# A change to a kernel

A Trainium2 kernel in raw Bass. Each change is traced through the code before it is run; then its result is given, and at the end why.

## The inputs

From the reference program:

~~~python
D_MODEL = 1024
BATCH = 1
SEQ = 256
DEPTH = 2
MEM_LEN = 256
POOL_WIDTH = D_MODEL // 2
POOL_GROUPS = 4
POOL_WINDOWS = (2, 4, 8, 16)
POOL_GROUP_IN = POOL_WIDTH // POOL_GROUPS
POOL_GROUP_OUT = D_MODEL // POOL_GROUPS
CONV_WIDTH = D_MODEL // 2
CONV_KERNEL = 31
IN_COLS = POOL_WIDTH + 2 * CONV_WIDTH + 2 * D_MODEL
N_XHEADS = 4
XHEAD_DIM = D_MODEL // N_XHEADS
D_FF = 2816
N_EXPERTS = 8
TOP_K = 2
N_DENSE = (DEPTH + 1) // 2
N_MOE = DEPTH // 2
EPS = 1e-6
kernel_name = "hybrid_pool_conformer_xattn_moe_trunk"
_drawn_inputs = setup_inputs
def setup_inputs(seed: int = 0) -> dict:
    key = jax.random.key(seed)
    ks = iter(jax.random.split(key, 32))
    f32 = jnp.float32
    def w(shape, fan_in):
        return jax.random.normal(next(ks), shape, f32) * (fan_in ** -0.5)
    def gain(shape):
        return 1.0 + 0.01 * jax.random.normal(next(ks), shape, f32)
    def bias(shape):
        return 0.01 * jax.random.normal(next(ks), shape, f32)
    return {
        "x": jax.random.normal(next(ks), (BATCH, SEQ, D_MODEL), f32),
        "mem": jax.random.normal(next(ks), (BATCH, MEM_LEN, D_MODEL), f32),
        "g_mix": gain((DEPTH, D_MODEL)),
        "w_in": w((DEPTH, D_MODEL, IN_COLS), D_MODEL),
        "w_pool": w((DEPTH, POOL_GROUPS, POOL_GROUP_IN, POOL_GROUP_OUT), POOL_GROUP_IN),
        "pool_scale": 1.0 + 0.02 * jax.random.normal(next(ks), (DEPTH, D_MODEL), f32),
        "w_dw": w((DEPTH, CONV_KERNEL, 1, CONV_WIDTH), CONV_KERNEL),
        "b_dw": bias((DEPTH, CONV_WIDTH)),
        "conv_ln_g": gain((DEPTH, CONV_WIDTH)),
        "conv_ln_b": bias((DEPTH, CONV_WIDTH)),
        "w_conv_out": w((DEPTH, CONV_WIDTH, D_MODEL), CONV_WIDTH),
        "w_mix_out": w((DEPTH, D_MODEL, D_MODEL), D_MODEL),
        "g_xattn": gain((DEPTH, D_MODEL)),
        "g_mem": gain((DEPTH, D_MODEL)),
        "w_xq": w((DEPTH, D_MODEL, D_MODEL), D_MODEL),
        "w_xkv": w((DEPTH, D_MODEL, 2 * D_MODEL), D_MODEL),
        "w_xo": w((DEPTH, D_MODEL, D_MODEL), D_MODEL),
        "g_ffn": gain((DEPTH, D_MODEL)),
        "w_ffn_gu": w((N_DENSE, D_MODEL, 2 * D_FF), D_MODEL),
        "w_ffn_down": w((N_DENSE, D_FF, D_MODEL), D_FF),
        "w_router": w((N_MOE, D_MODEL, N_EXPERTS), D_MODEL),
        "b_router": bias((N_MOE, N_EXPERTS)),
        "w_moe_gu": w((N_MOE, N_EXPERTS, D_MODEL, 2 * D_FF), D_MODEL),
        "w_moe_down": w((N_MOE, N_EXPERTS, D_FF, D_MODEL), D_FF),
        "g_final": gain((D_MODEL,)),
    }
def setup_inputs(seed=0):
    import zlib
    import numpy as np
    out = dict(_drawn_inputs(seed))
    spreads = {}
    factors = {'g_mix': 3.067,
     'conv_ln_g': 6.317,
     'conv_ln_b': 4.026,
     'g_xattn': 8.0,
     'g_mem': 8.0,
     'g_final': 185.002,
     'g_ffn': 8.0,
     'b_router': 64.0}
    for name, (base, spread) in spreads.items():
        noise = np.random.default_rng([zlib.crc32(name.encode()), seed]).standard_normal(out[name].shape)
        drawn = base * np.exp(spread * noise) if base else spread * noise
        out[name] = jnp.asarray(drawn.astype(out[name].dtype))
    for name, factor in factors.items():
        out[name] = (out[name] * factor).astype(out[name].dtype)
    return out
~~~

## The kernel

This version passes the check below. Parts that the changes do not touch are left out, as marked.

~~~python
import math
from contextlib import ExitStack
import concourse.bass as bass
from concourse import mybir
F32 = mybir.dt.float32
F32R = mybir.dt.float32r
I32 = mybir.dt.int32
ALU = mybir.AluOpType
ACT = mybir.ActivationFunctionType
X_AXIS = mybir.AxisListType.X
P = 128
EPS = 1e-6
UNIT = 2048
RING_A = 4
RING_M = 11
HL = 3
WARM = 7
WARM_UP = (11, 7)
# ... lines 19 to 26 stand in the diff
        self.of = {}
        self.before = {}
        self.last = [None] * 8
    def add(self, label, bank):
        self.used[bank] += 1
        assert label not in self.of, label
        self.of[label] = (bank, self.used[bank])
        self.before[label], self.last[bank] = self.last[bank], label
# ... lines 35 to 69 left out
def trunk(nc, x, mem, g_mix, w_in, w_pool, pool_scale, w_dw, b_dw, conv_ln_g, conv_ln_b, w_conv_out,
          w_mix_out, g_xattn, g_mem, w_xq, w_xkv, w_xo, g_ffn, w_ffn_gu, w_ffn_down, w_router,
          b_router, w_moe_gu, w_moe_down, g_final, out):
    DEPTH, D = g_mix.shape
    S = x.shape[1]
    KC = D // P
# ... lines 76 to 78 left out
    TAPS = w_dw.shape[1]
# ... lines 80 to 84 left out
    FF = w_ffn_down.shape[1]
    FB = 256
    NB = FF // FB
    NE = w_moe_gu.shape[1]
# ... lines 89 to 91 left out
    NA = len(units)
    index = {u: n for n, u in enumerate(units)}
    MW = [1024, 1024, 512, 256]
    MB = len(MW)
    assert sum(MW) == FF
    F0 = [sum(MW[:b]) for b in range(MB)]
    PIECES = [(b, h) for b in range(MB) for h in range(max(1, MW[b] // 512))]
    MP = len(PIECES)
    piece = {bh: n for n, bh in enumerate(PIECES)}
# ... lines 101 to 106 stand in the diff
    plan.add(("vec2",), 3)
    def norm_id(kind, L):
        return {"mix": (0, 4), "mem": (1, 1), "xattn": (2, 5), "ffn": (3, 6), "final": (7, 7)}[kind][L]
    def plan_norm(kind, L, at=(4, 5, 6, 7), pieces=range(4)):
        for b in pieces:
            plan.add(("norm", norm_id(kind, L), b), at[b])
# ... lines 113 to 116 left out
    for (kind, L, j) in units:
        if kind in ("a", "b"):
# ... lines 119 to 131 left out
        elif kind in ("mix", "xo") and j % 2 == 0:
# ... lines 133 to 148 left out
        if (kind, j) in (("mix", 3), ("q", 0)):
# ... lines 150 to 180 left out
    GATHER_BANK = (1, 6, 7, 4)
    for b in range(4):
        plan.add(("gather", b), GATHER_BANK[b])
    base = list(plan.used)
    per = BankPlan()
# ... lines 186 to 192 stand in the diff
        if b == 1:
            for h in range(2):
                per.add(("hT", 0, h), HT_BANK[h])
        for h in range(2):
            per.add(("u", b, h), U_BANK[h])
# ... lines 198 to 208 left out
    with ExitStack() as ctx:
        def sb(name, shape, dt=F32):
            return ctx.enter_context(nc.sbuf_tensor(name, shape, dt))
        def sem(name):
            return ctx.enter_context(nc.semaphore(name))
        bank = [ctx.enter_context(nc.psum_tensor(f"bank{b}", [P, 512], F32)) for b in range(8)]
        bank_full = [sem(f"bank_full{b}") for b in range(8)]
# ... lines 216 to 225 left out
        _, qTh, _, kTl, vl, arena = share(
# ... lines 227 to 229 left out
        raw = [arena[:, s * UNIT:(s + 1) * UNIT] for s in range(RING_M)]
        at = RING_A * UNIT
# ... lines 232 to 256 left out
        rows = gate_b[:, 0:3 * P].rearrange("p (r n) -> p r n", r=3)
        WH = sb("WH", [P, HL, UNIT], F32R)
        WL = sb("WL", [P, HL, UNIT], F32R)
        xs = sb("xs", [P, NT, D])
        xn = sb("xn", [P, NT, D])
# ... lines 262 to 268 stand in the diff
            [("ysb", [P, D], F32), ("sgm", [P, D], F32)],
            [("upper_r", [P, P], F32R), ("ones_r", [P, P], F32R)])
        hTh, hTl, early_h = share([("hTh", [P, 2, S], F32R), ("hTl", [P, 2, S], F32R)],
                                  [("early_h", [P, D], F32)])
        fin_gain = early1[:, :].rearrange("p (k n) -> p k n", k=KC)
        XH, XF = share([("XH", [P, KC, S], F32R)], [("XF", [P, KC, S], F32)])
# ... lines 275 to 285 left out
        hhm = sh[:, :, :].rearrange("p a b -> p (a b)")
# ... lines 287 to 289 left out
        ident = sb("ident", [P, P])
# ... lines 291 to 348 left out
        raw_landed = [sem(f"raw_landed{s}") for s in range(RING_M)]
        hi_ready, lo_ready, unit_used = sem("hi_ready"), sem("lo_ready"), sem("unit_used")
        x_in = [sem(f"x_in{t}") for t in range(NT)]
        mem_in_s, rows_in, router_in, grow_in, gfin_in = (sem(n) for n in (
            "mem_landed", "rows_in", "router_in", "grow_in", "gfin_in"))
        c_id0, c_id, c_one, c_iota, c_cnt0, c_cnt, c_pad, vec_ready = (sem(n) for n in (
            "const_zeroed", "const_ident", "const_ones", "const_iota", "count_iota", "count_ready",
            "pads_zero", "vec_ready"))
        c_count = sem("const_count")
        c_half, c_eps = sem("const_minus_half"), sem("const_eps")
        sq_done, var_ready, rstd_ready, xn_ready, ht_hi, ht_lo = (sem(n) for n in (
            "sq_done", "var_ready", "rstd_ready", "xn_ready", "ht_hi", "ht_lo"))
        mT_hi, mT_lo, sig_b, cu_ready, gate_ready, pu_ready = (sem(n) for n in (
            "mT_hi", "mT_lo", "sig_b", "cu_ready", "gate_ready", "pu_ready"))
        pool_step, pooled_hi, pooled_lo, zp_ready, conv_step = (sem(n) for n in (
            "pool_step", "pooled_hi", "pooled_lo", "zpool_ready", "conv_step"))
        cen_ready, csq_ready, csum, cstd, crstd, cnorm, csilu, s_hi, s_lo = (sem(n) for n in (
            "conv_centred", "conv_squared", "conv_chunks_summed", "conv_std", "conv_rstd", "conv_normed",
            "conv_silu", "s_hi", "s_lo"))
        pool_tail, gate_scaled = sem("pool_tail"), sem("gate_scaled")
        zc_ready, z_ready, z_hi, z_lo, x_add, kT_ready, v_ready, qT_ready = (sem(n) for n in (
            "zc_ready", "z_ready", "z_hi", "z_lo", "x_add", "kT_ready", "v_ready", "qT_ready"))
        k_hi, k_lo, v_hi, v_lo, q_hi, p_hi = (sem(n) for n in ("k_hi", "k_lo", "v_hi", "v_lo", "q_hi", "p_hi"))
        mx_ready, nmx_ready, p_exp, rden, p_norm, pT_ready, o_hi, o_lo = (sem(n) for n in (
            "mx_ready", "nmx_ready", "p_exp", "rden", "p_norm", "pT_ready", "o_hi", "o_lo"))
        silu_done, h_ready, hT_hi, hT_lo = (sem(n) for n in ("silu_done", "h_ready", "hT_hi", "hT_lo"))
        tab_ready, wrg_ready, xT_early, xT_late, route, ex_ready, sel_ready = (sem(n) for n in (
            "table_ready", "wrg_ready", "xT_early", "xT_late", "route", "ex_ready", "sel_ready"))
        zero_ready, rq_ready, tri_ready, top_ready, x_gained = (sem(n) for n in (
            "zero_ready", "rq_ready", "tri_ready", "top_ready", "x_gained"))
        zeros_set, xrows_zero, dispatch, xrows_out, xg_in, gate_pair = (sem(n) for n in (
            "zeros_set", "xrows_zeroed", "dispatch", "rows_dispatched", "rows_loaded",
# ... lines 381 to 396 stand in the diff
        POOL_STEPS = 2 + 3 * CC
        def full(label):
            b, k = plan.of[label]
            return bank_full[b], k
        def upto(turn, each, first):
            return turn * each + first
        def heavy(turn, each, first):
            if isinstance(turn, int) and turn <= LOOP_FROM:
                return (turn + 1) // 2 * each + first
            return turn * each + (first - LOOP_FROM // 2 * each)
# ... lines 407 to 449 left out
            return full(label) if label else (unit_used, used_at[n])
        def mthrough(i, turn):
            off, label = i // NM, moe_result(i % NM)
            if label:
# ... lines 454 to 471 stand in the diff
        views = ((pu, 0), (s1, 0), (s2, 1), (s1, 0), (s2, 1))
        part = early_h[:, 0:512].rearrange("p (c s) -> p c s", c=2)
        XN = {("mix", 0): 0, ("mem", 0): 1, ("mix", 1): 2, ("ffn", 1): 3}
        def xadd(L, stage, i):
            return 12 * L + {"mix": 0, "xo": 4, "ffn": 8}[stage] + i + 1
# ... lines 477 to 543 left out
        def wdst(kind, slot):
            r = raw[slot]
            if kind in ("a", "b", "pin", "gate", "k", "q"):
                return r.rearrange("p (k n) -> p k n", k=8)
            if kind == "wpool":
                return r[:, 0:1024].rearrange("p (g n) -> p g n", g=4)
            if kind == "gu":
                return r.rearrange("p (k s f) -> p k s f", k=4, s=2)
            if kind == "down":
                return r.rearrange("p (k n) -> p k n", k=2)
# ... lines 554 to 559 stand in the diff
        def width(n):
            return 1024 if n < NA and units[n][0] == "wpool" else UNIT
        block = ctx.enter_context(nc.Block())
        @block.sync
        def _(sp):
            sp.dma_start(xs[:, 0, :], x[0].rearrange("(t p) d -> p t d", p=P)[:, 0]).then_inc(x_in[0], 16)
            sp.dma_start(rows[0:DEPTH * KC, 0, :], g_mix.rearrange("l (k p) -> (l k) p", p=P)).then_inc(gmix_in, 16)
            sp.dma_start(wdst("a", 0)[:, 0:4], wsrc(*units[0])[:, 0:4]).then_inc(first_half, 16)
            sp.dma_start(wdst("a", 0)[:, 4:8], wsrc(*units[0])[:, 4:8]).then_inc(raw_landed[0], 16)
            sp.dma_start(wdst("b", 1), wsrc(*units[1])).then_inc(raw_landed[1], 16)
            r = DEPTH * KC
            for src in (g_xattn, g_mem, g_ffn, pool_scale, b_dw, conv_ln_g, conv_ln_b):
                v = src.rearrange("l (k p) -> (l k) p", p=P)
                sp.dma_start(rows[r:r + v.shape[0], 0, :], v).then_inc(rows_in, 16)
# ... lines 574 to 576 left out
            sp.dma_start(brow[:, :], b_router).then_inc(rows_in, 16)
            for n, (kind, L, j) in list(enumerate(units))[2:]:
                if n == 3:
                    sp.dma_start(mem_in, mem[0].rearrange("(t p) d -> p t d", p=P)).then_inc(mem_in_s, 16)
                if n >= RING_A:
                    sp.wait_ge(lo_ready, n - RING_A + 1)
                dst, src = wdst(kind, n % RING_A), wsrc(kind, L, j)
                if kind == "gu":
                    for s in range(2):
                        sp.dma_start(dst[:, :, s, :], src[:, :, s, :]).then_inc(raw_landed[n % RING_A], 16)
                else:
                    sp.dma_start(dst, src).then_inc(raw_landed[n % RING_A], 16)
            def load_expert_unit(e, i):
                kind, b, q = moe[i]
                s = i % RING_M
                if kind == "down":
                    if b < MB - 1:
                        w = w_moe_down[0].rearrange("e (b p k) n -> e b p (k n)", k=2, p=P)
                        src = w[bass.ds(e, 1), F0[b] // 256 + q].rearrange("o p n -> (o p) n")
                        sp.dma_start(raw[s], src).then_inc(raw_landed[s], 16)
                    else:
                        w = w_moe_down[0].rearrange("e (b k p) n -> e b p k n", k=2, p=P)
                        src = w[bass.ds(e, 1), F0[b] // 256 + q].rearrange("o p k n -> (o p) k n")
                        sp.dma_start(wdst("down", s), src).then_inc(raw_landed[s], 16)
                    return
                w = w_moe_gu[0].rearrange("e (k p) (s f) -> e p k s f", p=P, s=2)
                f0, fw = F0[b], MW[b]
                if kind == "gu":
                    ks = KC * 128 // fw
                    dst = raw[s].rearrange("p (k s f) -> p k s f", s=2, f=fw)
                    for h in range(2):
                        src = w[bass.ds(e, 1), :, ks * q:ks * q + ks, h, f0:f0 + fw].rearrange("o p k f -> (o p) k f")
                        sp.dma_start(dst[:, :, h, :], src).then_inc(raw_landed[s], 16)
                else:
# ... lines 611 to 616 stand in the diff
                    sp.wait_ge(lo_ready, last_dense[i] + 1)
                elif i == RING_A:
                    sp.wait_ge(s_lo, CC * DEPTH)
                    sp.wait_ge(o_lo, 4 * DEPTH)
                load_expert_unit(0, i)
            def slot_free(i, turn):
                if i < RING_M:
# ... lines 624 to 630 stand in the diff
                sp.wait_ge(g_lo, upto(turn, 2, 4))
                sp.dma_start(xg[0:count], xblock[bass.ds(e, 1), 0:count].rearrange("o p d -> (o p) d")
                             ).then_inc(xg_in, 16)
            def rows_of(turn):
                return HALF if turn in LIGHT else P
            def expert_at(i):
                return sp.value_load(order[0:1, i:i + 1], min_val=1, max_val=NE - 1)
            for i in range(RING_M, NM):
                sp.wait_ge(lo_ready, NA + i - RING_M + 1)
                load_expert_unit(0, i)
# ... lines 641 to 646 stand in the diff
                    if i == 22:
                        load_rows(turn + 1, turn, rows_of(turn + 1))
            sp.wait_ge(nit_ready, 1)
            n = sp.value_load(n_it[0:1, 0:1], min_val=NE - 1, max_val=2 * NE - 1)
            with sp.Fori(LOOP_FROM, n) as it:
# ... lines 652 to 671 stand in the diff
                m, t = divmod(r, 2)
                sp.wait_ge(out_ready, r)
                sp.dma_start(out[0].rearrange("(t p) d -> p t d", p=P)[:, t, m * 512:m * 512 + 512],
                             xn[:, t, m * 512:m * 512 + 512]).then_inc(stored, 16)
            sp.wait_ge(stored, 4 * 16)
        LANDS = {"gu": 32}
        landed = [0] * RING_M
        dense_landed = []
        for n, (kind, L, j) in enumerate(units):
            landed[n % RING_A] += LANDS.get(kind, 16)
            dense_landed.append(landed[n % RING_A])
        landed_base = list(landed)
        moe_landed, per_slot = [], [0] * RING_M
# ... lines 685 to 690 stand in the diff
            g.memset(ident[:, :], 0.0).then_inc(c_id0, 1)
            g.memset(upper, 1.0).then_inc(c_id0, 1)
            g.memset(ones, 1.0).then_inc(c_one, 1)
            pool.wait_ge(c_id0, 2)
            g.affine_select(out=ident[:, :], in_=ident[:, :], compare_op=ALU.not_equal, fill=1.0, base=0,
# ... lines 696 to 836 left out
        def _(act):
# ... lines 838 to 921 left out
            for n, (kind, L, j) in enumerate(units):
# ... lines 923 to 1072 left out
                if kind == "down" and j < NB - 2:
                    act.wait_ge(*full(("hT", L, j + 1)))
                    a.activation(hTh[:, :, :], bk(("hT", L, j + 1))[:, :].rearrange("p (c s) -> p c s", c=2),
                                 ACT.Copy).then_inc(hT_hi, 1)
                if kind == "down" and j == NB - 2:
                    act.wait_ge(*full(("hT", L, j + 1)))
                    for t in range(NT):
# ... lines 1080 to 1083 left out
                        a.activation(hTh[:, :, ts],
                                     bk(("hT", L, j + 1))[:, :].rearrange("p (c s) -> p c s", c=2)[:, :, ts],
                                     ACT.Copy).then_inc(hT_hi, 1)
# ... lines 1087 to 1089 left out
            def gather_hi(banks, at_full):
                for b in banks:
# ... lines 1092 to 1095 left out
                    ins.then_inc(g_hi, 1)
# ... lines 1097 to 1100 left out
            a.activation(cnts[:, 3:4], cnts[:, 2:3], ACT.Silu).then_inc(tab_ready, 1)
            act.sem_inc(y_out, 2)
            act.sem_inc(y_stored, 16)
            def rows_hi(b, turn, rows_full, whole, half):
                act.wait_ge(*rows_full)
                if half:
                    ins = a.activation(XF[:, 4 * b:4 * b + 2, P:P + HALF], rows_T(b, turn)[:, 0:2, 0:HALF], ACT.Copy)
                    if not whole:
                        ins.then_inc(g_hi, 1)
                    ins = a.activation(XF[:, 4 * b + 2:4 * b + 4, P:P + HALF], rows_T(b, turn)[:, 2:4, 0:HALF], ACT.Copy)
                    if not whole:
                        ins.then_inc(g_lo, 1)
# ... lines 1113 to 1141 stand in the diff
                if last:
                    return
                act.wait_ge(y_out, upto(turn, 2, 4))
                for m in range(2):
                    act.dma_start(xblock[turn, 0:HALF, m * 512:m * 512 + 512], ysb[m * HALF:m * HALF + HALF, 0:512]
                                  ).then_inc(y_stored, 16)
# ... lines 1148 to 1154 stand in the diff
                    act.wait_ge(*mfull(("g", b, h), turn))
                    act.wait_ge(h_ready, heavy(turn, MP, 2 * NB + before_block[b]))
                    w = min(MW[b], 512)
                    a.activation(sgm[:, h * 512:h * 512 + w], mbk(("g", b, h))[:, 0:w], ACT.Silu).then_inc(silu_done, 1)
                def hT_hi_m(b):
                    for h in range(max(1, MW[b] // 512)):
                        act.wait_ge(*mfull(("hT", b, h), turn))
                        w = min(MW[b], 512)
                        a.activation(hThm[:, h * 512:h * 512 + w], mbk(("hT", b, h))[:, 0:w],
                                     ACT.Copy).then_inc(hT_hi, 1)
# ... lines 1165 to 1167 left out
                for i, (kind, b, q) in enumerate(moe):
# ... lines 1169 to 1182 left out
                    if (kind, b) == ("down", MB - 1):
                        act.wait_ge(y_stored, stored_before(turn))
                        for m in range(2):
                            act.wait_ge(*mfull(("y", m), turn))
                            a.activation(ysb[:, m * 512:m * 512 + 512], bank[3 + m][:, :],
                                         ACT.Copy).then_inc(y_out, 1)
                        act.wait_ge(y_out, upto(turn, 2, 4))
# ... lines 1190 to 1214 left out
        def _(dve):
# ... lines 1216 to 1224 left out
            def lo_expert(i, half):
                if half == 0:
                    dve.wait_ge(hi_ready, NA + i + 1)
                hs = slice(half * 1024, half * 1024 + 1024)
# ... lines 1229 to 1260 left out
            def conv_taps(L, count):
                for _ in range(count):
# ... lines 1263 to 1265 left out
                    half, i = divmod(i, 2 * TAPS)
# ... lines 1267 to 1602 left out
            def gather_lo(banks, want):
                for b in banks:
                    dve.wait_ge(g_hi, want(b))
                    for c in range(2):
                        kk = 2 * b + c
# ... lines 1608 to 1623 left out
            def sort_experts(part):
# ... lines 1625 to 1627 left out
                if part == 1:
# ... lines 1629 to 1631 left out
                    v.tensor_scalar(n_it[:, 0:1], cnts[0:1, 0:1], float(NE), float(NE - 1), ALU.mult, ALU.add
                                    ).then_inc(nit_ready, 1)
# ... lines 1634 to 1643 left out
            def rows_lo(b, turn, whole, half):
                if not whole:
                    return
                dve.wait_ge(g_hi, upto(turn, 2, 4 + b + 1))
                v.tensor_tensor(XL[:, 4 * b:4 * b + 4, 0:P], rows_T(b, turn),
                                XH[:, 4 * b:4 * b + 4, 0:P].bitcast(F32), ALU.subtract).then_inc(g_lo, 1)
            def add_early(p):
                j, m = divmod(p, 2)
                t = j % NT
                ms = slice(m * 512, m * 512 + 512)
                if p == 0:
                    dve.wait_ge(early_in, 2 * NT * 16)
                if j >= NT:
                    dve.wait_ge(early_add, p - 2 * NT + 1)
# ... lines 1658 to 1670 stand in the diff
                        ins = v.tensor_scalar(PM[:, t, :].rearrange("p (r s) -> p r s", r=2),
# ... lines 1672 to 1688 stand in the diff
                    v.tensor_tensor(WL[:, (NA + i) % HL, :], raw[i % RING_M],
                                    WH[:, (NA + i) % HL, :].bitcast(F32), ALU.subtract).then_inc(lo_ready, 1)
                def hT_lo_m(b):
                    for h in range(max(1, MW[b] // 512)):
                        hs = slice(h * 512, h * 512 + min(MW[b], 512))
                        dve.wait_ge(hT_hi, heavy(turn, MP, NB + 1 + piece[b, h] + 1))
                        v.tensor_tensor(hTlm[:, hs], mbk(("hT", b, h))[:, 0:min(MW[b], 512)], hThm[:, hs].bitcast(F32),
                                        ALU.subtract).then_inc(hT_lo, 1)
                def gated(b, h, label, up):
                    hs = slice(h * 512, h * 512 + min(MW[b], 512))
                    dve.wait_ge(silu_done, heavy(turn, MP, 2 * NB + piece[b, h] + 1))
                    dve.wait_ge(*mfull(label, turn))
                    v.tensor_tensor(hhm[:, hs], sgm[:, hs], up, ALU.mult).then_inc(h_ready, 1)
# ... lines 1702 to 1755 left out
        def _(pe):
            te = nc.tensor
# ... lines 1758 to 1937 left out
            def token_major(n, kind, L, j, left_h, left_l, ready=None, between=None, router=False):
# ... lines 1939 to 1942 left out
                for t in range(NT):
# ... lines 1944 to 1946 left out
                    for k in range(4):
                        kk = 4 * kh + k
# ... lines 1949 to 1996 left out
            for n, (kind, L, j) in enumerate(units):
# ... lines 1998 to 2064 left out
                elif kind == "xo":
                    token_major(n, kind, L, j, XH, XL, j < 2 and (lambda k: (o_lo, 4 * L + k // 2 + 1)),
                                router=(L, j) == (1, 3))
                    if (L, j) == (1, 2):
                        for i in range(2):
                            ps = claim(("xT", i))
                            for t in range(NT):
                                pe.wait_ge(x_add, xadd(1, "xo", t))
                                for c in range(2):
                                    kk = 2 * i + c
# ... lines 2075 to 2079 left out
                elif kind == "gu":
# ... lines 2081 to 2084 left out
                    for t in range(NT):
# ... lines 2086 to 2088 left out
                        for k in range(4):
                            kk = 4 * (j % 2) + k
# ... lines 2091 to 2161 left out
            def gather(b):
                ps = claim(("gather", b))
                for t in range(NT):
                    pe.wait_ge(PM0_ready, t + 1)
                    for c in range(2):
                        kk = 2 * b + c
# ... lines 2168 to 2181 left out
            def rows_m(b, turn, ps):
                if isinstance(turn, int) and turn == 0:
                    pe.wait_ge(first_rows, 16)
                else:
                    pe.wait_ge(xg_in, upto(turn, 16, 0))
                for c in range(4):
                    ins = te.transpose(ps[:, c * P:c * P + P], xg[:, (4 * b + c) * P:(4 * b + c) * P + P],
                                       ident[:, :])
                return ins
            def light_tensor(turn, nth, last=False):
                def both(outs, lefts, rights, start, stop):
# ... lines 2193 to 2252 stand in the diff
                        ins.then_inc(PT_turned, 1)
            def turn_tensor(turn, first=False):
                def hT_m(b):
                    for h in range(max(1, MW[b] // 512)):
                        pe.wait_ge(h_ready, heavy(turn, MP, 2 * NB + piece[b, h] + 1))
                        ps = claim_m(("hT", b, h), turn)
                        for c in range(min(MW[b], 512) // P):
                            o = h * 512 + c // 2 * 2 * P
                            cols = hhm[:, o + c % 2:o + 2 * P:2] if b < MB - 1 else hhm[:, o + c * P:o + c * P + P]
                            ins = te.transpose(ps[:, c * P:c * P + P], cols, ident[:, :])
                        done_m(ins, ("hT", b, h))
                for i, (kind, b, q) in enumerate(moe):
                    if first and i < 4:
                        pe.wait_ge(g_lo, i + 1)
                    if first and i == 4:
                        for bb in (0, 5, 2, 3):
                            pe.wait_ge(*read(plan.last[bb]))
                    if not first and i == 0:
                        pe.wait_ge(g_lo, upto(turn, 2, 3))
                    if not first and i == 2:
                        pe.wait_ge(g_lo, upto(turn, 2, 4))
                    if kind == "down" and q % 2 == 0:
                        pe.wait_ge(hT_lo, heavy(turn, MP, NB + 1 + piece[b, q // 2] + 1))
                    pe.wait_ge(lo_ready, heavy(turn, NM, NA + i + 1))
                    wh, wl = WH[:, (NA + i) % HL, :], WL[:, (NA + i) % HL, :]
                    if kind in ("g", "u"):
# ... lines 2279 to 2282 left out
                        for k in range(2):
                            kk = 2 * q + k
# ... lines 2285 to 2292 left out
                    elif kind == "gu":
                        fw, ks = MW[b], KC * 128 // MW[b]
# ... lines 2295 to 2298 left out
                        for k in range(ks):
                            kk = ks * q + k
# ... lines 2301 to 2312 left out
                    else:
# ... lines 2314 to 2316 left out
                        for m in range(2):
                            ps = claim_m(("y", m), turn) if opens else bank[3 + m]
                            ms = slice(m * 512, m * 512 + 512)
                            for k in range(2):
                                ks = slice((2 * q + k) * P, (2 * q + k) * P + P)
# ... lines 2322 to 2369 left out
~~~

## The check

Each version is built for the chip and then run in the instruction-level simulator with its race detector on. The run must end, and the outputs must be finite and agree with the reference within bounds. A version can fail by a data race, a semaphore race, a deadlock, NaN or inf, wrong values, a read of memory that it has not written, or a refusal by the build. The simulator fills memory that was never written with NaN and refuses most reads of bytes that still belong to an earlier tile. The race detector takes semaphore waits and drains, with what follows from them, as order. Queue order serves between TensorE's matmuls and transposes, except in the row-tile case below; on another engine it does not order a compute instruction's write after an earlier compute instruction's read, whatever the distance. It also counts as data races, when nothing orders them, two engines on one PSUM bank and 32-partition quadrant, reads included; two matmuls from different row tiles of one tiling mode into one bank and quadrant; and two Pool instructions in which different Q7 cores both read or both write the same 16 partitions, the cores being counted from each operand's start partition. A wait on an engine's compute instruction covers its earlier compute instructions. Most reads of SBUF or PSUM bytes last written under another tensor's name are refused, padding included.

## Change 1, to the kernel above

~~~diff
--- before.py
+++ after.py
@@ -19,8 +19,7 @@
 HALF = P // 2
 LIGHT = (1, 3, 5, 7)
 LOOP_FROM = 6
-TURN_H = {10: 0, 18: 1, 26: 2, 30: 3}
-TURN_ROWS = {26: 0, 28: 1}
+SEGS = ((0, 512), (512, 512), (1024, 384))
 class BankPlan:
     def __init__(self):
         self.used = [0] * 8
@@ -101,6 +100,7 @@
     before_block = [sum(c < b for c, h in PIECES) for b in range(MB)]
     moe = expert_units(MW)
     NM = len(moe)
+    NS = len(SEGS)
     assert NM % RING_M == 0 and NM % HL == 0
     plan = BankPlan()
     plan.add(("vec",), 3)
@@ -186,7 +186,8 @@
     G_BANK, U_BANK, HT_BANK = (0, 5), (1, 6), (2, 7)
     ROWS_BANK = (6, 1)
     SC_BANK = (0, 5, 2, 6)
-    LIGHT_ROWS = (0, 1)
+    LIGHT_ROWS = (1, 4)
+    LIGHT_G, LIGHT_U = (0, 5, 2), (1, 6, 7)
     for b in range(2):
         for h in range(2):
             per.add(("g", b, h), G_BANK[h])
@@ -262,7 +263,7 @@
         MH, ML, hThm, hTlm, early0, early1, hTf, xT = share(
             [("MH", [P, KC * S], F32R), ("ML", [P, KC * S], F32R)],
             [("hThm", [P, D], F32R), ("hTlm", [P, D], F32R), ("early0", [P, D], F32), ("early1", [P, D], F32)],
-            [("hTf", [P, D], F32)],
+            [("hTf", [P, 2 * D], F32)],
             [("xT", [P, KC, S], F32)])
         SH, SL, ysb, sgm, upper_r, ones_r = share(
             [("SH", [P, CC, S], F32R), ("SL", [P, CC, S], F32R)],
@@ -381,16 +382,18 @@
             "gate_pair"))
         y_out, y_stored, early_go, early_in, early_add = (sem(n) for n in (
             "y_evicted", "y_stored", "early_go", "early_in", "early_added"))
-        nit_ready, cur_ready, PM_ready, PM0_ready, PT_ready, g_hi, g_lo, out_ready, stored = (
-            sem(n) for n in ("nit_ready", "cur_ready", "PM_ready", "PM0_ready", "PT_ready", "gather_hi",
+        nit_ready, PM_ready, PM0_ready, PT_ready, g_hi, g_lo, out_ready, stored = (
+            sem(n) for n in ("nit_ready", "PM_ready", "PM0_ready", "PT_ready", "gather_hi",
                              "gather_lo", "out_ready", "stored"))
         first_half, hi_half, lo_half, gmix_in, first_hi, first_lo = (sem(n) for n in (
             "first_half", "hi_half", "lo_half", "gmix_in", "first_hi", "first_lo"))
         gained, out_scaled = sem("gained"), sem("out_scaled")
         order_ready, first_rows, scatter_done = (sem(n) for n in ("order_ready", "first_rows", "scatter_done"))
-        light_used, light_g, light_u, light_y, light_silu, light_h, light_T, light_hT = (sem(n) for n in (
-            "light_unit_used", "light_g_done", "light_u_done", "light_y_done", "light_silu_done", "light_h_ready",
+        light_used, light_gu, light_y, light_silu, light_h, light_T, light_hT = (sem(n) for n in (
+            "light_part_used", "light_gu_done", "light_y_done", "light_silu_done", "light_h_ready",
             "light_hT_turned", "light_hT_ready"))
+        light_landed = [sem(f"light_landed{s}") for s in range(RING_M)]
+        LIGHT_DOWN = (0, 1, 2, 8, 4, 5, 6, 9, 3, 7, 10)
         light_rows, PT_turned = sem("light_rows_turned"), sem("PT_turned")
         ROUTE_RANK, ROUTE_DIFF, ROUTE_COUNT, ROUTE_PICK, ROUTE_SORT = 9, 12, 13, 14, 24
         DISPATCH_STEPS = 41
@@ -454,18 +457,11 @@
                 b, k = per.of[label]
                 return bank_full[b], heavy(turn, per.used[b], off * per.used[b] + base[b] + k)
             return unit_used, heavy(turn, used_per, off * used_per + used_base + moe_used[i % NM])
-        def light_result(i):
-            kind, b, q = moe[i]
-            if kind in ("g", "u") and q == 3:
-                return light_g if kind == "g" else light_u
-            if kind == "gu" and q == MW[b] // 128 - 1:
-                return light_u
-            return light_y if (kind, b) == ("down", MB - 1) else light_used
-        def light_through(i, nth):
-            s = light_result(i)
-            per_turn = [light_result(j) is s for j in range(NM)]
-            extra = {id(light_g): MB - 2}.get(id(s), 0)
-            return s, nth * (sum(per_turn) + extra) + sum(per_turn[:i + 1])
+        def light_through(stage, k, nth):
+            last = k == (10 if stage == 2 else KC - 1)
+            if last:
+                return (light_y, nth + 1) if stage == 2 else (light_gu, nth * 2 * NS + stage * NS + NS)
+            return light_used, nth * 24 + 7 * stage + k + 1
         xn_b = xn[:, :, :].rearrange("p t d -> p (t d)")
         s1 = xn_b[:, 0:W1].rearrange("p (c s) -> p c s", c=CC)
         s2 = xn_b[:, W1:W1 + W2].rearrange("p (c s) -> p c s", c=CC - 1)
@@ -554,6 +550,8 @@
             return r.rearrange("p (k n) -> p k n", k=4)
         def gathered(b):
             return bank[GATHER_BANK[b]][:, :].rearrange("p (c s) -> p c s", c=2)[:, :, 0:P]
+        def light_sg(j):
+            return (sgm[:, 0:512], sgm[:, 512:1024], hhm[:, 0:384])[j]
         def rows_T(b, turn):
             at = LIGHT_ROWS if isinstance(turn, int) and turn in LIGHT else ROWS_BANK
             return bank[at[b]][:, :].rearrange("p (c s) -> p c s", c=4)
@@ -611,6 +609,34 @@
                     h = 0 if kind == "g" else 1
                     src = w[bass.ds(e, 1), :, 2 * q:2 * q + 2, h, f0:f0 + fw].rearrange("o p k f -> (o p) k f")
                     sp.dma_start(raw[s].rearrange("p (k f) -> p k f", k=2), src).then_inc(raw_landed[s], 16)
+            def load_light_row(e, stage, r):
+                w = w_moe_gu[0].rearrange("e (k p) (s f) -> e k s p f", p=P, s=2)
+                src = w[bass.ds(e, 1), r, stage].rearrange("o p f -> (o p) f")
+                sp.dma_start(arena[:, r * FF:r * FF + FF], src).then_inc(light_landed[r], 16)
+            def load_light_down(e, u):
+                half = FF // 2
+                if u == 10:
+                    w = w_moe_down[0].rearrange("e (h f) n -> e f h n", h=2)
+                    src = w[bass.ds(e, 1), half - P:half].rearrange("o p h n -> (o p) h n")
+                    sp.dma_start(wdst("down", u), src).then_inc(light_landed[LIGHT_DOWN[u]], 16)
+                    return
+                f0 = u // 5 * half + u % 5 * 256
+                src = w_moe_down[0][bass.ds(e, 1), f0:f0 + 256].rearrange("o (p k) n -> (o p) (k n)", k=2)
+                sp.dma_start(raw[u], src).then_inc(light_landed[LIGHT_DOWN[u]], 16)
+            def load_light_turn(e, turn, nth, last=False):
+                for r in range(KC):
+                    u = (r * FF + FF - 1) // UNIT
+                    sp.wait_ge(lo_ready, heavy(turn, NM, max(NA - RING_M + u + 1, 0 if isinstance(turn, int) else
+                                                             LOOP_FROM // 2 * NM)))
+                    load_light_row(e, 0, r)
+                for r in range(KC):
+                    sp.wait_ge(*light_through(0, r, nth))
+                    load_light_row(e, 1, r)
+                    if r == 4 and not last:
+                        load_rows(turn + 1, turn, rows_of(turn + 1))
+                for u in range(11):
+                    sp.wait_ge(*light_through(1, (u * UNIT + UNIT - 1) // FF, nth))
+                    load_light_down(e, u)
             last_dense = {i: max(n for n in range(NA) if n % RING_A == i) for i in range(RING_A)}
             for i in (0, 3, 1, 4, 5, 2, *range(6, RING_M)):
                 if i < RING_A:
@@ -624,7 +650,7 @@
                     i, turn = i + NM, turn - 1
                 i -= RING_M
                 if isinstance(turn, int) and turn in LIGHT:
-                    sp.wait_ge(*light_through(i, LIGHT.index(turn)))
+                    sp.wait_ge(*light_through(2, i - NM + RING_M, LIGHT.index(turn)))
                 else:
                     sp.wait_ge(lo_ready, heavy(turn, NM, NA + i + 1))
             def load_rows(e, turn, count=P):
@@ -641,6 +667,9 @@
             sp.wait_ge(order_ready, 1)
             for turn in range(1, LOOP_FROM):
                 e = expert_at(turn + 1)
+                if turn in LIGHT:
+                    load_light_turn(e, turn, LIGHT.index(turn))
+                    continue
                 for i in range(NM):
                     slot_free(i, turn)
                     load_expert_unit(e, i)
@@ -652,20 +681,14 @@
                 e = sp.value_load(order[0:1, bass.ds(it - LOOP_FROM, 1)], min_val=0, max_val=NE - 1)
                 for i in range(NM):
                     if i < RING_M:
-                        sp.wait_ge(*light_through(NM - RING_M + i, LIGHT.index(LOOP_FROM - 1)))
+                        sp.wait_ge(*light_through(2, i, LIGHT.index(LOOP_FROM - 1)))
                         sp.wait_ge(lo_ready, heavy(it, NM, max(NA + i - RING_M + 1, LOOP_FROM // 2 * NM)))
                     else:
                         slot_free(i, it)
                     load_expert_unit(e, i)
                     if i == 22:
                         load_rows(it + 1, it)
-            e = expert_at(NE)
-            for i in range(NM):
-                if i < RING_M:
-                    sp.wait_ge(lo_ready, heavy(n, NM, max(NA + i - RING_M + 1, LOOP_FROM // 2 * NM)))
-                else:
-                    sp.wait_ge(*light_through(i - RING_M, LIGHT.index(NE - 1)))
-                load_expert_unit(e, i)
+            load_light_turn(expert_at(NE), n, LIGHT.index(NE - 1), True)
             sp.dma_start(fin_gain, g_final.rearrange("(o k p) -> o k p", o=1, p=P).to_broadcast([P, KC, P])
                          ).then_inc(gfin_in, 16)
             for r in range(1, 4):
@@ -685,6 +708,14 @@
         for i, (kind, b, q) in enumerate(moe):
             per_slot[i % RING_M] += LANDS.get(kind, 16)
             moe_landed.append(per_slot[i % RING_M])
+        def heavy_landed(i, turn):
+            s = i % RING_M
+            return raw_landed[s], heavy(turn, per_slot[s], landed_base[s] + moe_landed[i])
+        def row_in(stage, r, nth):
+            return light_landed[r], (48 * nth + 16 * stage) + 16
+        def down_in(u, nth):
+            s = LIGHT_DOWN[u]
+            return light_landed[s], 48 * nth + 48 if s < KC else 16 * nth + 16
         @block.gpsimd
         def _(pool):
             g = nc.gpsimd
@@ -1113,29 +1144,19 @@
                 if whole:
                     a.activation(XH[:, 4 * b:4 * b + 4, 0:P], rows_T(b, turn), ACT.Copy).then_inc(g_hi, 1)
             def light_scalar(turn, nth, last=False):
-                def silu(b):
-                    act.wait_ge(light_g, nth * MB + b + 1)
-                    w = MW[b] // 2
-                    a.activation(sgm[:, b % 2 * 512:b % 2 * 512 + w], bank[G_BANK[b % 2]][:, 0:w], ACT.Silu
-                                 ).then_inc(light_silu, 1)
-                def hT_copy(b):
-                    act.wait_ge(light_T, nth * MB + b + 1)
-                    w = MW[b] // 2
-                    a.activation(hTf[:, b % 2 * 512:b % 2 * 512 + w], bank[HT_BANK[b % 2]][:, 0:w], ACT.Copy
-                                 ).then_inc(light_hT, 1)
-                for b in range(MB - 1):
-                    silu(b)
-                    hT_copy(b)
+                for j in range(NS):
+                    act.wait_ge(light_gu, nth * 2 * NS + j + 1)
+                    a.activation(light_sg(j), bank[LIGHT_G[j]][:, 0:SEGS[j][1]], ACT.Silu).then_inc(light_silu, 1)
+                for j, (o, w) in enumerate(SEGS):
+                    act.wait_ge(light_T, nth * NS + j + 1)
+                    a.activation(hTf[:, o:o + w], bank[LIGHT_G[j]][:, 0:w], ACT.Copy).then_inc(light_hT, 1)
                 if last:
-                    silu(MB - 1)
                     act.wait_ge(PT_turned, 1)
                     a.activation(PT, bank[LIGHT_ROWS[0]][:, 0:S].rearrange("p (t s) -> p t s", t=NT),
                                  ACT.Copy).then_inc(PT_ready, 1)
                 else:
                     for b in range(2):
                         rows_hi(b, turn, (light_rows, 2 * nth + b + 1), True, False)
-                    silu(MB - 1)
-                hT_copy(MB - 1)
                 act.wait_ge(y_stored, stored_before(turn))
                 act.wait_ge(light_y, nth + 1)
                 a.activation(ysb[:, 0:512], bank[3][:, :], ACT.Copy).then_inc(y_out, 2)
@@ -1148,7 +1169,7 @@
             def turn_scalar(turn, next_rows):
                 def hi_m(i):
                     s = i % RING_M
-                    act.wait_ge(raw_landed[s], upto(turn, per_slot[s], landed_base[s] + moe_landed[i]))
+                    act.wait_ge(*heavy_landed(i, turn))
                     act.wait_ge(*mthrough(i - HL, turn))
                     a.activation(WH[:, (NA + i) % HL, :], raw[s], ACT.Copy).then_inc(hi_ready, 1)
                 def silu(b, h):
@@ -1658,13 +1679,6 @@
                 v.scalar_tensor_tensor(xs[:, t, ms], early[j][:, ms], early_gate[:, j:j + 1], xs[:, t, ms],
                                        ALU.mult, ALU.add).then_inc(early_add, 1)
             def light_vector(turn, nth, last=False):
-                def gated(b):
-                    w = MW[b] // 2
-                    hs = slice(b % 2 * 512, b % 2 * 512 + w)
-                    dve.wait_ge(light_silu, nth * MB + b + 1)
-                    dve.wait_ge(light_u, nth * MB + b + 1)
-                    v.tensor_tensor(hhm[:, hs], sgm[:, hs], bank[U_BANK[b % 2]][:, 0:w], ALU.mult).then_inc(light_h, 1)
-                gated(0)
                 if last:
                     dve.wait_ge(dispatch, DISPATCH_STEPS)
                     for t in range(NT):
@@ -1672,17 +1686,15 @@
                                               iota[:, 0:HALF].unsqueeze(1).to_broadcast([P, 2, HALF]),
                                               cur[:, 0, t:t + 1], None, ALU.is_equal)
                     ins.then_inc(PM_ready, 1)
-                gated(1)
-                if last:
                     for p in range(4 * NT):
                         add_early(p)
-                gated(2)
-                if last:
-                    gated(3)
-                    return
-                for b in range(2):
-                    rows_lo(b, turn, True, False)
-                gated(3)
+                for j, (o, w) in enumerate(SEGS):
+                    dve.wait_ge(light_silu, nth * NS + j + 1)
+                    dve.wait_ge(light_gu, nth * 2 * NS + NS + j + 1)
+                    v.tensor_tensor(light_sg(j), light_sg(j), bank[LIGHT_U[j]][:, 0:w], ALU.mult).then_inc(light_h, 1)
+                if not last:
+                    for b in range(2):
+                        rows_lo(b, turn, True, False)
             def turn_vector(turn, next_rows):
                 def lo_m(i):
                     dve.wait_ge(hi_ready, heavy(turn, NM, NA + i + 1))
@@ -2193,60 +2205,42 @@
                     for r in range(2):
                         ins = te.matmul(outs[r * HALF:r * HALF + HALF], lefts, rights[r], start=start, stop=stop)
                     return ins
-                def hT_m(b):
-                    pe.wait_ge(light_h, nth * MB + b + 1)
-                    ps = bank[HT_BANK[b % 2]]
-                    for c in range(MW[b] // 2 // P):
-                        o = b % 2 * 512 + c // 2 * 2 * P
-                        cols = hhm[:, o + c % 2:o + 2 * P:2] if b < MB - 1 else hhm[:, o:o + P]
-                        ins = te.transpose(ps[:, c * P:c * P + P], cols, ident[:, :])
+                for stage, banks in enumerate((LIGHT_G, LIGHT_U)):
+                    for r in range(KC):
+                        if stage == 0 and r in (0, 4):
+                            pe.wait_ge(g_lo, upto(turn, 2, 3 + r // 4))
+                        pe.wait_ge(*row_in(stage, r, nth))
+                        for j, (o, w) in enumerate(SEGS):
+                            at = r * FF + o
+                            ins = both(bank[banks[j]][:, 0:w], XF[:, r, P:P + HALF],
+                                       (arena[:, at:at + w], arena[:, at + FF // 2:at + FF // 2 + w]), r == 0, r == KC - 1)
+                            if r == KC - 1:
+                                ins.then_inc(light_gu, 1)
+                        if r < KC - 1:
+                            ins.then_inc(light_used, 1)
+                for j, (o, w) in enumerate(SEGS):
+                    pe.wait_ge(light_h, nth * NS + j + 1)
+                    for c in range(w // P):
+                        f = c // 2 * 2 * P
+                        cols = light_sg(j)[:, f + c % 2:f + 2 * P:2] if 4 * j + c < 10 else light_sg(j)[:, f:f + P]
+                        ins = te.transpose(bank[LIGHT_G[j]][:, c * P:c * P + P], cols, ident[:, :])
                     ins.then_inc(light_T, 1)
-                for i, (kind, b, q) in enumerate(moe):
-                    if i == 0:
-                        pe.wait_ge(g_lo, upto(turn, 2, 3))
-                    if i == 2:
-                        pe.wait_ge(g_lo, upto(turn, 2, 4))
-                    s = i % RING_M
-                    pe.wait_ge(raw_landed[s], upto(turn, per_slot[s], landed_base[s] + moe_landed[i]))
-                    w = raw[s]
-                    if kind in ("g", "u"):
-                        ps = bank[(G_BANK if kind == "g" else U_BANK)[b % 2]]
-                        for k in range(2):
-                            kk = 2 * q + k
-                            o = k * 1024
-                            ins = both(ps, XF[:, kk, P:P + HALF], (w[:, o:o + 512], w[:, o + 512:o + 1024]),
-                                       kk == 0, kk == KC - 1)
-                    elif kind == "gu":
-                        fw, ks = MW[b], KC * 128 // MW[b]
-                        hw = fw // 2
-                        for k in range(ks):
-                            kk = ks * q + k
-                            for h, banks in enumerate((G_BANK, U_BANK)):
-                                o = k * 2 * fw + h * fw
-                                ins = both(bank[banks[b % 2]][:, 0:hw], XF[:, kk, P:P + HALF],
-                                           (w[:, o:o + hw], w[:, o + hw:o + fw]), kk == 0, kk == KC - 1)
-                                if h == 0 and kk == KC - 1:
-                                    ins.then_inc(light_g, 1)
-                    else:
-                        if (b, q) == (0, 0):
-                            pe.wait_ge(y_out, upto(turn, 2, 2))
-                        if q == 0:
-                            pe.wait_ge(light_hT, nth * MB + b + 1)
-                        wide = MW[b] // 512 or 1
-                        for k in range(2):
-                            if b < MB - 1:
-                                o = b % 2 * 512 + (q % wide * 2 + k) * P + q // wide * HALF
-                            else:
-                                o = b % 2 * 512 + k * HALF
-                            ins = both(bank[3], hTf[:, o:o + HALF],
-                                       (w[:, k * 1024:k * 1024 + 512], w[:, k * 1024 + 512:k * 1024 + 1024]),
-                                       (b, q, k) == (0, 0, 0), (b, k) == (MB - 1, 1))
-                    ins.then_inc(light_result(i), 1)
-                    if i in TURN_H:
-                        hT_m(TURN_H[i])
-                    if i in TURN_ROWS and not last:
-                        rows_m(TURN_ROWS[i], turn, bank[LIGHT_ROWS[TURN_ROWS[i]]]).then_inc(light_rows, 1)
-                    if i == 29 and last:
+                pe.wait_ge(y_out, upto(turn, 2, 2))
+                for u in range(11):
+                    if u in (0, 2, 4):
+                        pe.wait_ge(light_hT, nth * NS + u // 2 + 1)
+                    pe.wait_ge(*down_in(u, nth))
+                    w = raw[u]
+                    for k in range(2):
+                        o = (2 * (u % 5) + k) * P + u // 5 * HALF if u < 10 else 10 * P + k * HALF
+                        ins = both(bank[3], hTf[:, o:o + HALF],
+                                   (w[:, k * 1024:k * 1024 + 512], w[:, k * 1024 + 512:k * 1024 + 1024]),
+                                   (u, k) == (0, 0), (u, k) == (10, 1))
+                    ins.then_inc(light_y if u == 10 else light_used, 1)
+                    if u in (5, 7) and not last:
+                        b = u // 2 - 2
+                        rows_m(b, turn, bank[LIGHT_ROWS[b]]).then_inc(light_rows, 1)
+                    if u == 7 and last:
                         pe.wait_ge(PM_ready, 1)
                         for t in range(NT):
                             ins = te.transpose(bank[LIGHT_ROWS[0]][:, t * P:t * P + P], PM[:, t, :], ident[:, :])
~~~

### Trace

1. Inventory in diff order.
- `SEGS` replaces `TURN_H` and `TURN_ROWS`; `NS` = 3.
- `LIGHT_ROWS` becomes banks (1, 4). `LIGHT_G` = (0, 5, 2), `LIGHT_U` = (1, 6, 7).
- `hTf` grows to [P, 2·D].
- Semaphores: `cur_ready` goes; `light_gu` replaces `light_g`/`light_u`; eleven `light_landed` appear, with the table `LIGHT_DOWN`.
- `light_through(stage, k, nth)` is new, and so is `light_sg` (`sgm` halves, `hhm[:, 0:384]`).
- SP gains `load_light_row`, `load_light_down`, `load_light_turn`; `slot_free` and the loop head are rewired.
- `heavy_landed`, `row_in`, `down_in` are wait targets; `turn_scalar` uses the first.
- `light_scalar`, `light_vector` and `light_tensor` are rewritten: eight full rows per stage, transposes, then eleven down units.

2. Are the row loads legal and in bounds? Row r takes `arena[:, r * FF:r * FF + FF]`, FF = 2816. Row 7 ends at 22528 = 11·2048, exactly the ring. The source `[ds(e,1), r, stage]` is [1, 128, 2816], matching the destination. They fit.

3. Are stage 0 rows ordered after the previous heavy turn? For turn 1, `heavy(1, NM, NA - RING_M + u + 1)` = NM + NA − 11 + u + 1, the lo pass of the last unit in slot u. NM = 12 + 12 + 6 + 3 = 33. Row 0 has u = 1, row 7 has u = 10. That pass waits on `hi_ready`, so the ScalarE read is covered too. The last turn keeps the clamp at 3·NM. This is ordered.

4. Do the counts of `light_used` and `light_gu` agree? PE adds 7 in stage 0, 7 in stage 1 and 10 in the down units: 24, as in `nth * 24 + 7 * stage + k + 1`. `light_gu` gains 3 per stage: 6 per turn. ScalarE waits nth·6 + j + 1, VectorE nth·6 + 3 + j + 1. `light_through(0, 7, nth)` gives 6·nth + 3, and stage 1 gives 6·nth + 6. They agree.

5. Is the memory under a down unit free? Unit u waits for stage 1 row (2048u + 2047)//2816. For u = 0..10 that is 0, 1, 2, 2, 3, 4, 5, 5, 6, 7, 7. Each is the last row overlapping that unit, and PE writes finish in order, so the bytes are safe.

6. The same waits must also protect the landing semaphore. `LIGHT_DOWN` = (0, 1, 2, 8, 4, 5, 6, 9, 3, 7, 10). Can a down DMA increment a semaphore whose stage 1 row is still being waited for?
- u = 0, 1, 2: semaphores 0, 1, 2, rows 0, 1, 2 consumed. Closed.
- u = 3: row 2 consumed, semaphore 8, unused by rows. Closed.
- u = 4: row 3 consumed, semaphore 4. Row 4 uses semaphore 4 as well.

7. Follow u = 4 at turn 1, nth = 0. Stage 0 row 4 brings `light_landed[4]` to 16, and PE waits for 16. SP then issues stage 1 row 4 with `.then_inc(light_landed[r], 16)`; PE will wait for (48·0 + 16·1) + 16 = 32. SP proceeds to the down loop. For u = 4 it waits `light_through(1, 3, 0)`: `light_used` ≥ 7 + 3 + 1 = 11. PE raises this with row 3's last matmul, before its `pe.wait_ge(*row_in(1, 4, 0))`. Then SP issues unit 4 with `.then_inc(light_landed[LIGHT_DOWN[u]], 16)`, semaphore 4 again.

8. Does anything else order them? SP never waits on `light_landed`. The intervening `load_rows` waits on `g_lo`, which says nothing of row 4. The waits for u = 0..3 reach only rows 0..2. Sharing the SP queue does not help: the Trainium skill's page on DMA states that completion is not FIFO per issuing engine, and that with two DMAs in flight on one semaphore a wait can pass before the first has fully landed. So the value 32 can be met by part of row 4 plus part of unit 4. PE's wait for 32 has unordered increments from two DMAs.

9. Others: u = 5 uses semaphore 5 after row 4 only; u = 6 uses semaphore 6 after row 5 only. Both repeat the fault. u = 7 uses 9, u = 8 uses 3 after row 6, u = 9 uses 7 after row 7, u = 10 uses 10. Those close. Totals are right (48 per turn for s < 8, otherwise 16), so nothing hangs on this.

10. Are the segment banks free? Before stage 0, banks 0, 5 and 2 had readers under the heavy turn's `h_ready` and `hT_lo` waits. Banks 1 and 6 held the rows, released through `g_lo`. Transposes rewrite 0, 5, 2 after `light_h`, which follows `light_silu`. Bank 1 rows at u = 5 follow `light_h` for j = 0. Bank 4 rows at u = 7 follow `y_out` ≥ 4 at turn 1, which covers the heavy eviction. No collision shows.

11. Is the mathematics right? Gate columns split at 1408 between partitions 0–63 and 64–127. Transposed chunks 0..9 are even/odd pairs; chunk 10 is contiguous. Unit u < 10 reads offset (2(u % 5) + k)·128 + u//5·64 against features u//5·1408 + (u % 5)·256 + 2p + k. Unit 10 pairs features 1280–1407 of each half with k = h. These match.

12. Does the larger `hTf` collide? It overlays `hThm` and `hTlm`, 2048 columns of a 4096-column group; only 1408 are written. ScalarE writes after `light_T`, past PE's heavy reads, and the next heavy turn rewrites both before reading. `light_sg` writes to `sgm` and `hhm` come after `light_gu`, hence after earlier PE reads. `early0` and `early1` lie beyond.

13. Can the slot return deadlock? For turn 2, slot i: i + 33 − 11 − 33 + 11 = i, so it waits on down unit i. That is reachable. In the last turn VectorE now does `add_early` before all three gated products; the issue of those early loads is in left-out lines, so nothing is concluded there.

14. Weighing: the data paths, banks and counts hold. The fault is in the reuse of `light_landed[4]`, `[5]` and `[6]`, where a down load is released one row too early for its semaphore. It lies in the very first light turn and does not depend on data. With real timing the values may come out right, but the detector should object to a wait that different increments can meet. The forecast is a semaphore race on `light_landed[4]`; a deadlock through the unseen early loads ranks well below it.

Verdict before the run: it fails with a semaphore race (chance of passing: 20 in 100).

### Result

The version failed with a semaphore race.

~~~text
SemaphoreRace: PE (I-11114) waits for semaphore $247 light_landed4 >= 32, which can be met by SP (I-451) (incremented it to 32) and also by SP (I-501) (incremented it to 48): on hardware the wait may pass after either.
~~~

## Trying a fix

Steps 6 to 9 found this: `light_landed4` >= 32 is PE's wait for stage 1 row 4; I-451 is that row's load, I-501, reaching 48, is down unit 4, released after row 3. Units 5 and 6 repeat it. Each needs a semaphore whose stage 1 row its release already covers: 3, 4 and 5, leaving 6 to unit 8.

~~~diff
--- before.py
+++ after.py
@@ -394,5 +394,5 @@
             "light_hT_turned", "light_hT_ready"))
         light_landed = [sem(f"light_landed{s}") for s in range(RING_M)]
-        LIGHT_DOWN = (0, 1, 2, 8, 4, 5, 6, 9, 3, 7, 10)
+        LIGHT_DOWN = (0, 1, 2, 8, 3, 4, 5, 9, 6, 7, 10)
         light_rows, PT_turned = sem("light_rows_turned"), sem("PT_turned")
         ROUTE_RANK, ROUTE_DIFF, ROUTE_COUNT, ROUTE_PICK, ROUTE_SORT = 9, 12, 13, 14, 24
~~~

Units 0 to 10 are released after rows 0, 1, 2, 2, 3, 4, 5, 5, 6, 7, 7; the row semaphores now are exactly those rows, with 8, 9 and 10 for the spare units. PE's wait for a row precedes its release, so the down increment is ordered after it. The table stays a permutation, so 48 and 16 still hold. The remaining risk is a fault hidden behind this one, such as the early additions now preceding the last turn's gated products. Chance of passing: 77 in 100.

The patched version passed the check.

The run confirms that the new tuple clears the race, at units 5 and 6 as well; the patched version was not run on a chip. It cures the fault: each down load's existing release now covers PE's earlier wait on its semaphore. No wait is added and nothing of the change is given up. The last turn's early additions, the forecast's open risk, passed too. The three units did not strictly need those semaphores: by the same rule, a release one row later for units 4, 5 and 6 would also order the increments. That was not run.

## Why change 1 failed

Among DMA loads on one semaphore, as here, an increment that a wait did not count is safe only if ordered after the wait or after the increments it counted; the race detector applies this. Before the change, a slot and its `raw_landed` semaphore were reused together, and `slot_free` waited for that slot's last use.

A run on a chip can go wrong: unit 4's early completions can fill row 4's count, and PE would multiply stale weights. That outcome was not run.

The trace in hindsight. The forecast was right, by the right cause. Steps 6 to 8 decided it and hold; step 9 rightly extended the fault to units 5 and 6, released by `light_used` >= 12 and >= 13. The pass of the patched version also settles, for the simulator, the questions of steps 10 to 13 on banks, `hTf` and the last turn. Step 13 left the early loads open because they stand in left-out lines, and step 10's account of the bank releases leans partly on left-out PE lines.

To carry over. When a DMA load reuses another load's landing semaphore, check that its issue is ordered after the consumer's wait on the earlier load of that same semaphore, or after all the increments which that wait counts; a wait that only frees the destination bytes may stop one row short.
